# A change to a kernel

A Trainium2 kernel in raw Bass. Each change is traced through the code before it is run; then its result is given, and at the end why.

## The inputs

From the reference program:

~~~python
D_MODEL = 1024
BATCH = 1
SEQ = 256
DEPTH = 2
CHUNK = 64
N_MIXERS = 2
N_ATTN_LAYERS = (DEPTH + 1) // 2
N_REC_LAYERS = DEPTH // 2
N_HEADS = 16
HEAD_DIM = D_MODEL // N_HEADS
LEFT_CHUNKS = 8
BAND_CHUNKS = LEFT_CHUNKS + 1
BAND = BAND_CHUNKS * CHUNK
MAX_REL_DIST = 128
N_REL = 2 * MAX_REL_DIST + 1
NEG_INF = -1e30
D_RNN = D_MODEL
N_RG_BLOCKS = 8
RG_BLOCK = D_RNN // N_RG_BLOCKS
CONV_WIDTH = 4
RG_C = 8.0
D_FF = 4 * D_MODEL
RMS_EPS = 1e-6
DEPTH_2 = 1
N_MEM = 256
EPS = 1e-6
GLA_HEADS = 4
GLA_DK = D_MODEL // (2 * GLA_HEADS)
GLA_DV = D_MODEL // GLA_HEADS
GLA_RANK = 16
GLA_GATE_NORM = 16.0
GLA_CHUNK = 64
DSA_HEADS = 8
DSA_KV_HEADS = 2
DSA_HD = D_MODEL // DSA_HEADS
IDX_HEADS = 8
IDX_DIM = 64
TOPK_MAX = 256
Q_BLOCK = 128
REL_BUCKETS = 32
REL_MAX_DIST = 128
X_HEADS = 4
X_HD = D_MODEL // X_HEADS
N_BRANCH = 3
W_IN_COLS = 11352
_drawn_inputs = setup_inputs
def setup_inputs(seed=0):
    out = dict(first_inputs(seed))
    for name, value in second_inputs(seed + 1).items():
        if name != "x":
            out[name + "_2"] = value
    return out
def setup_inputs(seed=0):
    import zlib
    import numpy as np
    out = dict(_drawn_inputs(seed))
    spreads = {}
    factors = {'rec_b_ga': 21.372,
     'rec_b_gx': 5.686,
     'g_mem_2': 8.0,
     'b_gla_a_2': 8.0,
     'g_gla_2': 8.0,
     'rel_bias_2': 6.223}
    for name, (base, spread) in spreads.items():
        noise = np.random.default_rng([zlib.crc32(name.encode()), seed]).standard_normal(out[name].shape)
        drawn = base * np.exp(spread * noise) if base else spread * noise
        out[name] = __import__('jax').numpy.asarray(drawn.astype(out[name].dtype))
    for name, factor in factors.items():
        out[name] = (out[name] * factor).astype(out[name].dtype)
    return out
~~~

## The kernel

This version passes the check below. Parts that the changes do not touch are left out, as marked.

~~~python
from contextlib import ExitStack
from math import log
import numpy as np
import concourse.bass as bass
from concourse import mybir
P = 128
S = 256
D = 1024
NC = D // P
F32 = mybir.dt.float32
F32R = mybir.dt.float32r
ALU = mybir.AluOpType
ACT = mybir.ActivationFunctionType
AX = mybir.AxisListType.X
RAW, HIS = 5, 3
PITCH = 383
TILE = 2048
# ... lines 18 to 20 left out
VEC = [("norm_mix", 16), ("norm_mlp", 16), ("norm_final", 8), ("rec_b_in", 16), ("rec_conv_w", 32),
       ("rec_conv_b", 8), ("rec_b_ga", 8), ("rec_b_gx", 8), ("rec_a_param", 8), ("rec_b_o", 8),
       ("g_pre_2", 8), ("g_post_2", 8), ("g_mem_2", 8), ("b_gla_a_2", 4), ("g_gla_2", 2)]
VCOL = {}
for _name, _n in VEC:
    VCOL[_name] = sum(n for _, n in VEC[:len(VCOL)])
NV = sum(n for _, n in VEC)
# ... lines 28 to 31 left out
    return out + [(f"w2_{n}", 15)]
def plan():
    out = [("wv", i) for i in range(4)] + [("wk", 0), ("wq", 0)]
    for i in range(1, 4):
        out += [("wk", i), ("wq", i)]
    out += [("wo", i) for i in range(4)] + [("mk", 0)] + mlp_plan(0) + [("mk", 1)]
# ... lines 38 to 45 stand in the diff
    for i in range(4):
        out += [("tg", i), ("wg", i)]
    out += [("tx", 0), ("wx", 0)]
    for i in range(1, 4):
        out += [("tx", i), ("wf", i - 1), ("wx", i)]
    return out + [("wf", 3)]
PLAN = plan()
# ... lines 53 to 55 left out
def build(nc, A, out):
    ctx = ExitStack()
    PE, ACTE, DVE, POOL, SP = nc.tensor, nc.scalar, nc.vector, nc.gpsimd, nc.sync
    def sem(name):
        return Count(ctx.enter_context(nc.semaphore(name)))
    c_hi, c_lo, c_w = sem("hi"), sem("lo"), sem("wdone")
    c_pe, c_act, c_dve, c_pool = sem("pe"), sem("act"), sem("dve"), sem("pool")
    c_raw = [sem(f"raw{i}") for i in range(RAW)]
# ... lines 64 to 68 left out
    def wait(eng, *toks):
        for tok in toks:
            if tok is None:
                continue
            c, n = tok
            if waited.get((id(eng), id(c)), 0) < n:
                waited[(id(eng), id(c))] = n
                eng.wait_ge(c.sem, n)
    def inc(ins, c, k=1):
        c.n += k
        ins.then_inc(c.sem, k)
        return (c, c.n)
    def act(o, i, f, after=(), **k):
        wait(ACTE, *after)
        return inc(ACTE.activation(o, i, f, **k), c_act)
    def dve(op, *a, after=(), **k):
        wait(DVE, *after)
        return inc(op(*a, **k), c_dve)
    def pool(op, *a, after=(), **k):
        wait(POOL, *after)
        return inc(op(*a, **k), c_pool)
    def last_pe(ins):
        return inc(ins, c_pe)
# ... lines 92 to 98 left out
    def place(name, off, free, dt=F32):
        return nc.alloc_sbuf_tensor_at(name, [P] + list(free), dt, offset=off)
    o_raw = region(RAW * 4 * TILE)
    o_hi = region(HIS * 4 * TILE)
    o_slot = [region(8192) for _ in range(15)]
    raw = [place(f"raw_{i}", o_raw + i * 8192, [TILE]) for i in range(RAW)]
    lo = [place(f"lo_{i}", o_raw + i * 8192, [TILE], F32R) for i in range(RAW)]
    hi = [place(f"hi_{i}", o_hi + i * 8192, [TILE], F32R) for i in range(HIS)]
    def slot(name, i, free=(NC, S), dt=F32, off=0):
        return place(name, o_slot[i] + off, free, dt)
    def small(name, free, dt=F32):
# ... lines 110 to 114 left out
    ones = small("ones", [P])
# ... lines 116 to 118 left out
    sq = [small(f"sq{i}", [S]) for i in range(4)]
    rms_t = small("rms_t", [S])
    rstd = small("rstd", [S])
    L = [small(f"L{i}", [512]) for i in range(2)]
    PT = [small(f"PT{i}", [512]) for i in range(2)]
    stat = small("stat", [16, 8])
    o_tmp = region(5 * 1024)
    tmp = [place(f"tmp{i}", o_tmp + 1024 * i, [S]) for i in range(5)]
    epsc = small("epsc", [1])
    dec = small("dec", [4, 4])
# ... lines 129 to 186 stand in the diff
        return w_tok[used[0] - 1]
    def mm3(o, ah, al, bh, bl, start, stop, skip=False):
        PE.matmul(o, ah, bh, start=start, stop=False, skip_group_check=skip)
        PE.matmul(o, ah, bl, start=False, stop=False, skip_group_check=skip)
        return PE.matmul(o, al, bh, start=False, stop=stop, skip_group_check=skip)
    free = [None] * 8
    def block(tile, x, j, b, by_tokens, k):
# ... lines 194 to 199 stand in the diff
                       k == 0, k == NC - 1)
        c = k * 256 + j * 128
        return mm3(o, wh[:, c:c + P], wl[:, c:c + P], xh[:, k, :], xl[:, k, :], k == 0, k == NC - 1)
    def halves(name, i, x, banks, by_tokens):
        tile = []
        def half(j):
            if j == 0:
                tile.append(take(name, i, False))
            wait(PE, free[banks[j]])
            for k in range(NC):
                m = block(tile[0], x, j, banks[j], by_tokens, k)
            return last_pe(m) if j == 0 else give(m)
        return half
    def both(name, i, x, banks, evac, by_tokens, ready):
        tile = take(name, i)
        t = [None, None]
        if ready is None:
            for j in range(2):
                b = banks[j]
                wait(PE, free[b])
                for k in range(NC):
                    m = block(tile, x, j, b, by_tokens, k)
                t = last_pe(m) if j == 0 else give(m)
                free[b] = evac(j, bank[b][:, 0:S], t)
        else:
            wait(PE, free[banks[0]], free[banks[1]])
            for k in range(NC):
                wait(PE, ready[k])
                for j in range(2):
                    m = block(tile, x, j, banks[j], by_tokens, k)
                    if j == 0 and k == NC - 1:
                        t0 = last_pe(m)
            t1 = give(m)
            free[banks[0]] = evac(0, bank[banks[0]][:, 0:S], t0)
            free[banks[1]] = evac(1, bank[banks[1]][:, 0:S], t1)
    def cols(name, i, x, banks, evac, ready=None):
        both(name, i, x, banks, lambda j, ps, t: evac(2 * i + j, ps, t), False, ready)
# ... lines 237 to 243 stand in the diff
            if i == 0:
                wait(PE, free[b])
            for k in range(2):
                c = k * 1024 + j * 128
                m = mm3(bank[b][:, (j % 2) * S:(j % 2 + 1) * S], wh[:, c:c + P], wl[:, c:c + P], xh[:, k, :], xl[:, k, :],
                        i == 0 and k == 0 and j % 2 == 0, i == n - 1 and k == 1, skip=True)
            if i == n - 1 and j % 2:
                done.append(last_pe(m) if j < NC - 1 else give(m))
        if i < n - 1 and part != 0:
            give(m)
        return done
# ... lines 255 to 262 stand in the diff
            free[b] = evac(i, j, ps, t) if by_tokens else evac(2 * i + j, ps, t)
        return [lambda: step(0), lambda: step(1)]
    def load(dst, src):
        return inc(SP.dma_start(dst, src), c_in, 16)
    h = slot("h", 0)
    t_eps = dve(DVE.memset, epsc[:, :], 1e-6)
    t_h = [inc(SP.dma_start(h[:, 2 * j:2 * j + 2, :], A["xT"][:, 2 * j:2 * j + 2, :]), c, 16)
           for j, c in enumerate([c_x0, c_x1, c_x2, c_x3])]
    t_one = inc(SP.dma_start(ones[:, :], A["ones"]), c_one, 16)
    t_vec = inc(SP.dma_start(vec[:, :], A["vec"]), c_vec, 16)
    issue_dma(0)
    issued[0] = 1
# ... lines 275 to 287 left out
    issue_dma(1)
    issued[0] = 2
    t_mem = inc(SP.dma_start(mem[:, :, :], A["memT"]), c_mem, 16)
    while issued[0] < RAW - 1:
        issue_dma(issued[0])
        issued[0] += 1
    sq_read = [None] * 4
    def logs():
        ACTE.preload_act_table_set("natural_log_exp_and_others")
    def mean_square(src, add=None, ready=None, after=(), hooks=()):
        acc, t_src, ts = sq[3], [], {}
        t_acc = None
        alone = 6 if hooks else 4
        def total(j):
            if j == alone:
                wait(PE, free[6])
            wait(PE, ts[j])
            sq_read[j % 3] = last_pe(PE.matmul(bank[6][:, 0:S], ones[:, :], sq[j % 3][:, :], start=j == alone, stop=j == NC - 1))
            if j == 6:
                wait(PE, t_acc)
                sq_read[3] = last_pe(PE.matmul(bank[6][:, 0:S], ones[:, :], acc[:, :], start=False, stop=False))
        for j in range(NC):
            t = ready[j] if ready else None
            if add is not None:
                done, bias = add
                i1 = bank[j // 2][:, (j % 2) * S:(j % 2 + 1) * S]
                if bias is None:
                    t = dve(DVE.tensor_tensor, src[:, j, :], i1, src[:, j, :], ALU.add, after=[done[j // 2]])
                else:
                    t = dve(DVE.scalar_tensor_tensor, out=src[:, j, :], in0=i1, scalar=gain(bias, j),
                            in1=src[:, j, :], op0=ALU.add, op1=ALU.add, after=[done[j // 2]])
                free[j // 2] = t
            t_src.append(t)
            if j == 0:
                t_acc = act(acc[:, :], src[:, j, :], ACT.Square, after=[t, sq_read[3], *after])
                continue
            t = act(sq[j % 3][:, :], src[:, j, :], ACT.Square, after=[t, sq_read[j % 3], *after])
            if j < alone:
                t_acc = pool(POOL.tensor_tensor, acc[:, :], acc[:, :], sq[j % 3][:, :], ALU.add, after=[t, t_acc])
                sq_read[j % 3] = t_acc
            else:
                ts[j] = t
                if not hooks:
                    total(j)
        if hooks:
            hooks[0]()
            total(6)
            total(7)
        t_ms = sq_read[1]
        if hooks:
            hooks[1]()
        else:
            more()
        t = act(rms_t[:, :], bank[6][:, 0:S], ACT.Ln, scale=1.0 / D, bias=epsc[:, 0:1], after=[t_ms, t_eps])
        free[6] = t
        t_r = act(rstd[:, :], rms_t[:, :], ACT.Exp, scale=-0.5, after=[t])
        return t_r, t_src
    def gained(src, name, g0, dst, t_src, after=()):
        return [dve(DVE.tensor_scalar, dst[:, j, :], src[:, j, :], gain(name, g0 + j), None, ALU.mult,
                    after=[t_src[j], *after]) for j in range(NC)]
    GROUPS = [(0, 1), (1, 2), (2, 4), (4, 6), (6, 8)]
    def spread(hg, t_g, x, t_r, after=()):
        xh, xl = x
        ready, t_m = {}, {}
        def product(g):
            a, b = GROUPS[g]
            t_m[g] = dve(DVE.tensor_tensor, hg[:, a:b, :], hg[:, a:b, :], rstd[:, :].unsqueeze(1).to_broadcast([P, b - a, S]),
                         ALU.mult, after=[t_r, *t_g[a:b]])
        product(0)
        for g, (a, b) in enumerate(GROUPS):
            t = act(xh[:, a:b, :], hg[:, a:b, :], ACT.Copy, after=[t_m[g], *after])
            if g + 1 < len(GROUPS):
                product(g + 1)
            t = dve(DVE.tensor_tensor, xl[:, a:b, :], hg[:, a:b, :], xh[:, a:b, :].bitcast(F32), ALU.subtract, after=[t])
            for j in range(a, b):
                ready[j] = t
        return ready
    def norm(src, name, g0, x, hg, add=None, ready=None, fill=None, after=(), hooks=(), preload=True):
# ... lines 366 to 368 left out
        if preload:
            logs()
        t_g = []
        if not hooks:
            flush()
        if ready and src is not hg and hooks:
            t_g = gained(src, name, g0, hg, [ready[j] for j in range(NC)], after)
        t_r, t_src = mean_square(src, add, ready, after, hooks)
        if fill:
            f1 = half(1)
        t_g = t_g or gained(src, name, g0, hg, t_src, after)
        out = spread(hg, t_g, x, t_r, after)
        flush()
        if fill:
            free[banks[0]] = evac(0, bank[banks[0]][:, 0:S], f0)
            free[banks[1]] = evac(1, bank[banks[1]][:, 0:S], f1)
            more()
# ... lines 386 to 390 left out
    tab_dram = A["scratch"]
    def tables():
        wait(PE, t_in)
        PE.matmul(bank[7][0:16, 0:384], relT[:, 0, :], selA[:, 0, :], start=True, stop=False)
        PE.matmul(bank[7][0:16, 0:384], relT[:, 1, :], selA[:, 1, :], start=False, stop=True)
        return last_pe(PE.matmul(bank[3][0:8, 0:384], relB[0:32, :], selB[0:32, :], start=True, stop=True))
# ... lines 397 to 403 stand in the diff
            t = act(Lb[:, a:b], Lb[:, a:b], ACT.Exp, scale=-1.0, bias=st[:, n:n + 1], accum_out=st[:, 2 + n:3 + n],
                    after=[t_max])
        t = dve(DVE.reciprocal, st[:, 4:6], st[:, 2:4], after=[t])
        for n, (a, b) in enumerate(tiles):
            t2 = dve(DVE.tensor_scalar, Lb[:, a:b], Lb[:, a:b], st[:, 4 + n:5 + n], None, ALU.mult, after=[t])
        return t2
    TT = [(0, 256), (256, 384)]
    head_n = [0]
    L_free, PT_free = [None, None], [None, None]
    def scores(qT, kT, sb_):
        wait(PE, free[sb_])
        PE.matmul(bank[sb_][:, 0:256], qT[:, P:S], kT, start=True, stop=True)
        return last_pe(PE.matmul(bank[sb_][:, 256:384], qT[:, 0:P], kT[:, 0:P], start=True, stop=True, skip_group_check=True))
    def soft(t_s, sb_, bias, mask, t_b):
# ... lines 418 to 420 left out
        if mask is None:
            for a, (o, e, c) in enumerate([(0, 256, 0), (256, 384, 128)]):
                t = dve(DVE.tensor_tensor_reduce, out=Lb[:, o:e], in0=bank[sb_][:, o:e], in1=bias[:, c:256], scale=-1.0,
                        scalar=3.4e38, op0=ALU.add, op1=ALU.min, accum_out=st[:, a:a + 1], after=[t_s, t_b, L_free[n % 2]])
            free[sb_] = t
        else:
            for a, (o, e, c) in enumerate([(0, 256, 0), (256, 384, 128)]):
                t = dve(DVE.tensor_tensor, Lb[:, o:e], bank[sb_][:, o:e], bias[:, c:256], ALU.add,
                        after=[t_s, t_b, L_free[n % 2]])
            free[sb_] = t
            for a, (o, e) in enumerate(TT):
                t = dve(DVE.tensor_tensor_reduce, out=Lb[:, o:e], in0=Lb[:, o:e], in1=mask[:, o:e], scale=-1.0,
                        scalar=3.4e38, op0=ALU.add, op1=ALU.min, accum_out=st[:, a:a + 1], after=[t])
        return n, softmax_tail(Lb, TT, None, t, None, st)
    def turn(n, t_p, pb, blocks, width):
# ... lines 436 to 438 left out
        t = last_pe(m)
        L_free[n % 2] = t
        t2 = act(PT[n % 2][:, 0:width], bank[pb][:, 0:width], ACT.Copy, after=[t, PT_free[n % 2]])
        free[pb] = t2
        return t2
    CAUSAL = [(256, 0), (0, 128), (128, 256)]
    def weigh(n, t_t, o, V, lo_, hi_):
        wait(PE, t_t)
        PE.matmul(o, V[:, 0, lo_:hi_], PT[n % 2][:, 0:256], start=True, stop=False)
        t = last_pe(PE.matmul(o[:, P:S], V[:, 1, lo_:hi_], PT[n % 2][:, 256:384], start=False, stop=True))
# ... lines 449 to 451 left out
    v = slot("v", 7, [2, D])
    oh, ol = slot("oh", 10, dt=F32R), slot("ol", 11, dt=F32R)
    def to_v(i, j, ps, t):
        return dve(DVE.tensor_copy, v[:, j, i * 256:(i + 1) * 256], ps, after=[t])
    def to_k(n, ps, t):
        return act(k[:, n, :], ps, ACT.Copy, after=[t])
    q_tok = {}
    def to_q(n, ps, t):
        q_tok[n] = act(q[:, n, :], ps, ACT.Copy, scale=0.125, after=[t])
# ... lines 461 to 465 left out
    free[7], free[3] = t1, t2
    t_tab = []
    for n0, n, tab, c in ((0, 16, tabA, c_tab), (16, 8, tabB, c_tab2)):
        wait(POOL, t2)
        t_tab.append(inc(POOL.dma_start(bass.AP(tab_dram.tensor, n0 * P * PITCH, [[P * PITCH, n], [PITCH, P], [1, PITCH]]),
                                        tab[0:n, 0:PITCH].unsqueeze(1).to_broadcast([n, P, PITCH])), c, 16))
    def toeplitz(dst, row, n, c, t):
# ... lines 473 to 488 stand in the diff
    t = act(z8[:, 0:8], ap_, ACT.Abs)
    t1 = dve(DVE.tensor_scalar, z8[:, 8:16], ap_, -1.0, 0.0, ALU.mult, ALU.max)
    t = act(z8[:, 16:24], z8[:, 0:8], ACT.Exp, scale=-1.0, after=[t])
    t = act(z8[:, 24:32], z8[:, 16:24], ACT.Ln, bias=1.0, after=[t])
    t = dve(DVE.tensor_tensor, z8[:, 32:40], z8[:, 8:16], z8[:, 24:32], ALU.add, after=[t, t1])
# ... lines 494 to 501 stand in the diff
            if i in fills:
                fills[i]()
            if i < n_heads:
                st1[i] = start(i)
            if 1 <= i <= n_heads:
                st2[i - 1] = middle(i - 1, st1[i - 1])
            if 2 <= i:
                end(i - 2, st2[i - 2])
# ... lines 510 to 515 left out
    def a_middle(i, s):
        return s[0], turn(s[0], s[1], 5, CAUSAL, 384)
    def a_end(i, s):
# ... lines 519 to 522 left out
        if i % 2:
            j = i // 2
            t1 = act(oh[:, j, :], bank[7][:, 0:S], ACT.Copy, after=[t])
            o_tok[j] = dve(DVE.tensor_tensor, ol[:, j, :], bank[7][:, 0:S], oh[:, j, :].bitcast(F32), ALU.subtract, after=[t1])
            free[7] = o_tok[j]
    def wo_part(i, part=None, done=None):
        wait(PE, o_tok[2 * i], o_tok[2 * i + 1])
        return rows("wo", i, 4, oh[:, 2 * i:2 * i + 2, :], ol[:, 2 * i:2 * i + 2, :], part, done)
    steps = []
    for i in range(1, 4):
        steps += in_steps("wk", i, x, (6, 3), to_k) + in_steps("wq", i, x, (6, 3), to_q)
    for i in range(3):
        steps += [lambda i=i: wo_part(i, 0), lambda i=i: wo_part(i, 1)]
    pipeline(16, a_start, a_middle, a_end, dict(enumerate(steps)))
    done = wo_part(3)
    mk, mv = slot("mk", 3), slot("mv", 4, [2, D])
    mk_tok, mv_tok = {}, {}
    wait(PE, m_ready[7])
    def mem_fill(name, i, banks=(7, 0)):
        def evac(j, ps, t):
            if name == "mk":
                mk_tok[i] = act(mk[:, 2 * i + j, :], ps, ACT.Copy, after=[t])
                return mk_tok[i]
            mv_tok[i] = act(mv[:, j, i * 256:(i + 1) * 256], ps, ACT.Copy, after=[t])
# ... lines 547 to 552 left out
    def mlp(layer, done, bias, fill):
        ready = norm(h, "norm_mlp", 8 * layer, x, hg, add=(done, bias), fill=fill)
        z_tok, z_free = {}, {}
        def to_z(n, ps, t):
            i, j = n // 2, n % 2
            t1 = act(zr[n % 4][:, :], ps, ACT.Relu, after=[t, z_tok.get(i - 2)])
            t2 = act(zh[i % 3][:, j, :], zr[n % 4][:, :], ACT.Square, after=[t1, z_free.get(i - 3)])
            t3 = dve(DVE.tensor_tensor, zf[n % 4][:, :], zr[n % 4][:, :], zr[n % 4][:, :], ALU.mult, after=[t1])
            z_tok[i] = dve(DVE.tensor_tensor, zl[i % 3][:, j, :], zf[n % 4][:, :], zh[i % 3][:, j, :].bitcast(F32),
                           ALU.subtract, after=[t2, t3, z_free.get(i - 3)])
            return t1
        def down(i):
            wait(PE, z_tok[i])
            d = rows(f"w2_{layer}", i, 16, zh[i % 3], zl[i % 3])
            z_free[i] = w_tok[used[0] - 1]
            return d
        for i in range(17):
            if i < 16:
                cols(f"w1_{layer}", i, x, (4, 5), to_z, ready if i == 0 else None)
# ... lines 572 to 574 left out
    done = mlp(0, done, None, mem_fill("mk", 0))
    ready = norm(h, "norm_mix", 8, x, hg, add=(done, None), fill=mem_fill("mk", 1))
    XW = S + 3
    xbr = place("xbr", o_slot[5], [NC, XW])
# ... lines 579 to 585 left out
    def to_y(n, ps, t):
        n -= 8
        y_tok[n] = act(yb[:, n, :], ps, ACT.Identity if n < 4 else ACT.Gelu_apprx_tanh, bias=gain("rec_b_in", 8 + n), after=[t])
        return y_tok[n]
    def to_x(n, ps, t):
        t1 = act(xbr[:, n, 3:XW], ps, ACT.Identity, bias=gain("rec_b_in", n), after=[t])
        t = dve(DVE.tensor_scalar, xc[:, n, :], xbr[:, n, 0:S], gain("rec_conv_w", n), gain("rec_conv_b", n),
                ALU.mult, ALU.add, after=[t1, t_pad])
        for w in range(1, 4):
            t = dve(DVE.scalar_tensor_tensor, out=xc[:, n, :], in0=xbr[:, n, w:w + S], scalar=gain("rec_conv_w", 8 * w + n),
# ... lines 596 to 652 left out
    free[0] = evac(0, bank[0][:, 0:S], f0)
    recur(6)
    free[1] = evac(1, bank[1][:, 0:S], f1)
    for i in range(4):
        wait(PE, gh_tok[2 * i + 1])
        done = rows("rout", i, 4, gh[:, 2 * i:2 * i + 2, :], gl[:, 2 * i:2 * i + 2, :])
    done = mlp(1, done, "rec_b_o", mem_fill("mk", 3))
# ... lines 660 to 662 left out
    t_r, t_src = mean_square(h, (done, None))
    t_g = gained(h, "norm_final", 0, hg, t_src)
# ... lines 665 to 672 left out
    free[b0] = evac(0, bank[b0][:, 0:S], f0)
    free[b1] = evac(1, bank[b1][:, 0:S], f1)
    ready = norm(h, "g_pre_2", 0, x, hg, ready=t_res, fill=mem_fill("mv", 1), preload=False)
# ... lines 676 to 688 left out
    gq, gk = slot("gq", 12, [4, S]), slot("gk", 12, [4, S], off=4096)
    gv = slot("gv", 13, [2, D])
    gb, kd = slot("gb", 14, [4, S]), slot("kd", 14, [4, S], off=4096)
    wait(ACTE, ready[0])
    t_late = inc(ACTE.dma_start(cm[:, :], A["cm"]), c_late, 16)
    t_late = inc(ACTE.dma_start(up[0:16, :], A["w_gla_a_up_2"][0]), c_late, 16)
    tok = {}
    def keep(name, dst, scale=1.0, base=0):
        def evac(n, ps, t):
            tok[name, n] = act(dst[:, n - base, :], ps, ACT.Copy, scale=scale, after=[t])
            return tok[name, n]
        return evac
    def keep_tokens(name, dst):
        def evac(i, j, ps, t):
            tok[name, i, j] = act(dst[:, j, i * 256:(i + 1) * 256], ps, ACT.Copy, after=[t])
            return tok[name, i, j]
        return evac
    def to_misc(n, ps, t):
        tok["misc", n] = act((ik, low)[n][:, :], ps, ACT.Copy, after=[t])
        return tok["misc", n]
    cols("misc", 0, x, (4, 5), to_misc, ready)
    t_T2 = toeplitz(T2[:, :, :], 16, 8, c_toep2, t_tab[1])
    for i in range(2):
        cols("iq", i, x, (4, 5), keep("iq", iq))
# ... lines 713 to 715 left out
    t = last_pe(m)
    t_iw = dve(DVE.tensor_scalar, iw[:, :, :].rearrange("p a b -> p (a b)"), bank[6][:, 0:64], 8 ** -0.5, 64 ** -0.5,
               ALU.mult, ALU.mult, after=[t])
    free[6] = t_iw
    score = {"t": None}
    rl_free = [None, None]
    def index_head(i):
# ... lines 723 to 726 left out
        t = last_pe(PE.matmul(bank[b][:, 256:384], iq[r:r + 64, i // 2, 0:P], ik[r:r + 64, 0:P], start=True, stop=True,
                              skip_group_check=True))
        t = act(rl[i % 2][:, :], bank[b][:, 0:384], ACT.Relu, after=[t, rl_free[i % 2]])
        free[b] = t
        ts = []
        for j, (a, e) in ((1, TT[0]), (0, TT[1])):
            w = iw[:, j, 16 + i:17 + i]
            if i == 0:
                ts.append(dve(DVE.tensor_scalar, sc[:, a:e], rl[0][:, a:e], w, None, ALU.mult, after=[t, t_iw]))
            else:
                ts.append(dve(DVE.scalar_tensor_tensor, out=sc[:, a:e], in0=rl[i % 2][:, a:e], scalar=w, in1=sc[:, a:e],
                              op0=ALU.mult, op1=ALU.add, after=[t, score["t"]]))
        score["t"] = rl_free[i % 2] = ts[-1]
    def top8(r):
        t = score["t"]
        src = sc if r == 0 else wk_
        ts = [dve(DVE.max, mx8[:, j, :], src[:, a:e], after=[t]) for j, (a, e) in enumerate(TT)]
        for j, (a, e) in enumerate(TT):
            t = dve(DVE.match_replace, wk_[:, a:e], mx8[:, j, :], src[:, a:e], TAKEN, after=[ts[j]])
# ... lines 746 to 748 left out
    cols("dk", 0, x, (4, 5), keep("dk", dk))
    for i in range(4, 8):
        index_head(i)
    score["t"] = dve(DVE.tensor_tensor, sc[:, :], sc[:, :], cm[:, :], ALU.add, after=[score["t"], t_late])
    toks("dv", 0, x, (4, 5), keep_tokens("dv", dv))
    top8(0)
    for i in range(4):
        cols("dq", i, x, (4, 5), keep("dq", dq, scale=128 ** -0.5))
        top8(1 + i)
    for i in (2, 3):
        m2 = mem_fill("mv", i)
        toks("mv", i, (mh, ml), (4, 5), lambda i_, j, ps, t: m2[2](j, ps, t))
        top8(3 + i)
    for i in range(2):
        cols("gq", i, x, (4, 5), keep("gq", gq))
        if i == 0:
            top8(7)
# ... lines 766 to 773 stand in the diff
        b = 6 + n % 2
# ... lines 775 to 781 stand in the diff
        t = act(w[:, :], w[:, :], ACT.Ln, bias=1.0, after=[t])
        t = dve(DVE.scalar_tensor_tensor, out=u[:, :], in0=u[:, :], scalar=0.0, in1=w[:, :], op0=ALU.min, op1=ALU.subtract,
                after=[t])
# ... lines 785 to 791 stand in the diff
            op1=ALU.mult, after=[tok["gq", n]])
        t = dve(DVE.tensor_tensor, kd[:, n, :], gk[:, n, :], en[:, :], ALU.mult, after=[t1, tok["gk", n]])
# ... lines 794 to 812 stand in the diff
        return soft(scores(dq[:, i, :], dk[:, i // 4, :], 4), 4, T2[:, i, :], mask, t_T2)
    y = {}
    def d_end(i, s):
        wait(PE, free[7])
        c = (i // 4) * 128
        t = weigh(s[0], s[1], bank[7][:, 0:S], dv, c, c + 128)
        o = tmp[i % 2]
        t = dve(DVE.tensor_tensor, o[:, :], bank[7][:, 0:S], sz[:, i, :], ALU.mult, after=[t, tok["dz", i], y.get(("d", i - 2))])
        free[7] = tok["sz free", i] = t
        t1 = act(yh[:, i, :], o[:, :], ACT.Copy, after=[t])
        y["d", i] = dve(DVE.tensor_tensor, yl[:, i, :], o[:, :], yh[:, i, :].bitcast(F32), ALU.subtract, after=[t1])
# ... lines 824 to 833 stand in the diff
    at = [slot(f"at{i}", 9, [2, P], off=1024 * i) for i in range(2)]
    ktT = [slot(f"ktT{i}", 9, [2, P], off=2048 + 1024 * i) for i in range(2)]
    st = [slot(f"st{i}", 9, [256], off=4096 + 1024 * i) for i in range(3)]
    gms = slot("gms", 14, [4, S])
    gdone, g_head, ms_t = {}, {}, {}
    def g_first(n):
        A_, K_ = at[n % 2], ktT[n % 2]
        wait(PE, e_t[n], free[0])
        for j in range(2):
            m = PE.matmul(bank[0][:, j * P:(j + 1) * P], kd[:, n, j * P:(j + 1) * P], gq[:, n, j * P:(j + 1) * P],
                          start=True, stop=True, skip_group_check=True)
        t = last_pe(m)
        t_at = dve(DVE.tensor_tensor, A_[:, :, :], bank[0][:, 0:S].rearrange("p (a b) -> p a b", a=2),
                   gmask[:, :].unsqueeze(1).to_broadcast([P, 2, P]), ALU.mult, after=[t, gdone.get(n - 2)])
        free[0] = t_at
        wait(PE, free[1])
        for j in range(2):
            m = PE.transpose(bank[1][:, j * P:(j + 1) * P], gk[:, n, j * P:(j + 1) * P], ident[:, :])
        t = last_pe(m)
        t_k = act(K_[:, :, :], bank[1][:, 0:S].rearrange("p (a b) -> p a b", a=2), ACT.Copy, after=[t, gdone.get(n - 2)])
        free[1] = t_k
        g_head[n] = (t_at, t_k)
    def g_states(n):
        K_ = ktT[n % 2]
        wait(PE, g_head[n][1], free[2], free[3])
        for c in range(3):
            r, j = (c % 2) * 64, c // 2
            m = PE.matmul(bank[2 + c % 2][:, j * 256:j * 256 + 256], K_[r:r + 64, j, :],
                          gv[r:r + 64, j, n * 256:(n + 1) * 256], start=True, stop=True, skip_group_check=True)
        t_u = last_pe(m)
        t = dve(DVE.tensor_copy, st[0][:, :], bank[2][:, 0:256], after=[t_u, gdone.get(n - 1)])
        t = dve(DVE.scalar_tensor_tensor, out=st[1][:, :], in0=st[0][:, :], scalar=dec[:, n, 1:2], in1=bank[3][:, 0:256],
                op0=ALU.mult, op1=ALU.add, after=[t])
        free[3] = t
        t = dve(DVE.scalar_tensor_tensor, out=st[2][:, :], in0=st[1][:, :], scalar=dec[:, n, 2:3], in1=bank[2][:, 256:512],
                op0=ALU.mult, op1=ALU.add, after=[t])
        free[2] = t
        g_head[n] += (t,)
    def g_second(n):
        A_ = at[n % 2]
        t_at, _, t_st = g_head[n]
        wait(PE, t_at, t_st)
        ts = []
        for m_ in range(2):
# ... lines 878 to 880 left out
            for j in range(2):
                PE.matmul(bank[b][:, j * P:(j + 1) * P], gv[:, j, c0:c0 + P], A_[:, j, :], start=j == 0, stop=False,
                          skip_group_check=True)
            for c in range(1, 4):
                m = PE.matmul(bank[b][:, c * 64:c * 64 + 64], st[c - 1][:, m_ * P:(m_ + 1) * P], gq[:, n, c * 64:c * 64 + 64],
                              start=False, stop=True, skip_group_check=True)
            gdone[n] = last_pe(m)
            free[b] = act(og[:, 2 * n + m_, :], bank[b][:, 0:S], ACT.Copy, after=[gdone[n]])
            ts.append(act(sq[m_][:, :], og[:, 2 * n + m_, :], ACT.Square, after=[free[b], sq_read[m_]]))
        t = pool(POOL.tensor_tensor, sq[2][:, :], sq[0][:, :], sq[1][:, :], ALU.add, after=[*ts, sq_read[2]])
        sq_read[0] = sq_read[1] = t
        return t
    def g_third(n, t):
        wait(PE, t, free[2])
        sq_read[2] = last_pe(PE.matmul(bank[2][:, 0:S], ones[:, :], sq[2][:, :], start=True, stop=True))
        free[2] = ms_t[n] = act(gms[:, n, :], bank[2][:, 0:S], ACT.Copy, after=[sq_read[2]])
    m_tok = {}
    def to_g(n, ps, t):
        tok["g", n] = act(tmp[3 + n % 2][:, :], ps, ACT.Sigmoid, after=[t, m_tok.get(n - 2), m_tok.get(n + 6)])
        return tok["g", n]
    def to_m(first):
        def evac(n, ps, t):
            if first:
                m_tok[n] = dve(DVE.tensor_tensor, merged[:, n, :], ps, tmp[3 + n % 2][:, :], ALU.mult, after=[t, tok["g", n]])
                return m_tok[n]
            t = dve(DVE.tensor_tensor, tmp[n % 2][:, :], ps, tmp[3 + n % 2][:, :], ALU.mult, after=[t, tok["g", n], m_tok.get(n - 2)])
            m_tok[n] = dve(DVE.tensor_tensor, merged[:, n, :], merged[:, n, :], tmp[n % 2][:, :], ALU.add, after=[t])
# ... lines 908 to 910 left out
    wait(PE, y["d", 7], tok["gv", 3, 1])
    for n in range(4):
        g_first(n)
        cols("ta", n, x, (4, 5), to_g)
# ... lines 915 to 917 left out
        cols("wd", n, Y, (6, 7), to_m(True))
# ... lines 919 to 923 left out
    dsa_done = w_tok[used[0] - 1]
    cols("xz", 0, x, (4, 5), to_zx)
# ... lines 926 to 928 left out
    logs()
    t_gr = act(gms[:, :, :], gms[:, :, :], ACT.Ln, scale=1.0 / 256, bias=epsc[:, 0:1], after=[ms_t[3]])
    t_gr = act(gms[:, :, :], gms[:, :, :], ACT.Exp, scale=-0.5, after=[t_gr])
    def g_out(i):
        w = tmp[i % 2]
        t = dve(DVE.scalar_tensor_tensor, out=w[:, :], in0=og[:, i, :], scalar=gain("g_gla_2", i % 2), in1=gms[:, i // 2, :],
                op0=ALU.mult, op1=ALU.mult, after=[t_gr, y.get(("g", i - 2))])
        t = dve(DVE.tensor_tensor, w[:, :], w[:, :], sz[:, i, :], ALU.mult, after=[t, tok["gz", i]])
        t1 = act(yh[:, i, :], w[:, :], ACT.Copy, after=[t, dsa_done])
        y["g", i] = dve(DVE.tensor_tensor, yl[:, i, :], w[:, :], yh[:, i, :].bitcast(F32), ALU.subtract,
                        after=[t1, dsa_done])
    def x_start(i):
        wait(PE, free[4], tok["xq", 2 * i + 1])
        for j, c in ((1, 0), (0, 256)):
            for k_ in range(2):
                m = PE.matmul(bank[4][:, c:c + 256], xq[:, 2 * i + k_, j * P:(j + 1) * P], mk[:, 2 * i + k_, :],
                              start=k_ == 0, stop=k_ == 1, skip_group_check=True)
        t = last_pe(m)
# ... lines 947 to 949 left out
        t = dve(DVE.tensor_scalar, Lb[:, :], bank[4][:, :], -1.0, None, ALU.mult, after=[t, L_free[n % 2]])
        free[4] = t
# ... lines 952 to 955 left out
    def x_end(i, s):
        n, t_t = s
        wait(PE, t_t)
        for m_ in range(2):
# ... lines 960 to 963 left out
            t = last_pe(PE.matmul(bank[b][:, 0:S], mv[:, 1, c:c + P], PT[n % 2][:, 256:512], start=False, stop=True))
            PT_free[n % 2] = t
            free[b] = y["x", 2 * i + m_] = act(ox[:, 2 * i + m_, :], bank[b][:, 0:S], ACT.Copy, after=[t])
# ... lines 967 to 970 left out
    steps = []
    for i in range(1, 4):
        steps += in_steps("xz", i, x, (2, 3), to_zx)
    pipeline(4, x_start, x_middle, x_end, dict(enumerate(steps)))
    t_zx = act(zx[:, :, :], zx[:, :, :], ACT.Silu, after=[tok["zx", 7], y["x", 7]])
    def x_out(a):
        b = a + 2
        t = dve(DVE.tensor_tensor, ox[:, a:b, :], ox[:, a:b, :], zx[:, a:b, :], ALU.mult, after=[t_zx, y["x", 7]])
# ... lines 979 to 987 stand in the diff
    f_tok = {}
    def last_in(n):
        t1 = act(fh[:, n, :], merged[:, n, :], ACT.Copy, after=[m_tok[n]])
        f_tok[n] = dve(DVE.tensor_tensor, fl[:, n, :], merged[:, n, :], fh[:, n, :].bitcast(F32), ALU.subtract, after=[t1])
    def last_rows(i):
        wait(PE, f_tok[2 * i + 1])
        return rows("wf", i, 4, fh[:, 2 * i:2 * i + 2, :], fl[:, 2 * i:2 * i + 2, :])
    for n in range(4):
        cols("tx", n, x, (4, 5), to_g)
        if n:
            last_rows(n - 1)
        wait(PE, y["x2"])
        cols("wx", n, (xh2, xl2), (6, 7), to_m(False))
        last_in(2 * n)
# ... lines 1002 to 1019 stand in the diff
    wait(SP, t_out)
    ctx.close()
def bucket(d):
    if d < 16:
        return d
    return min(31, 16 + int(log(d / 16) / log(8) * 16))
def constants():
# ... lines 1027 to 1037 left out
    return {
        "selA": selA, "selB": selB, "ones": np.ones((P, P), f), "ident": np.eye(P, dtype=f),
# ... lines 1040 to 1043 left out
def by_cols(w):
    return np.ascontiguousarray(w.reshape(NC, P, -1, 256).transpose(2, 1, 0, 3)).reshape(-1, P, TILE)
def by_rows(w):
    return np.ascontiguousarray(w.reshape(-1, 2, P, D).transpose(0, 2, 1, 3)).reshape(-1, P, TILE)
def feature(x):
    return np.ascontiguousarray(x.T.reshape(NC, P, S).transpose(1, 0, 2))
def kernel(**inputs):
# ... lines 1051 to 1055 left out
    gq, gk, gv, ga, gz, dq, dk, dv, iq, ik, iw, dz, xq, xz, ta, tg, tx = [win[:, cuts[i]:cuts[i + 1]] for i in range(17)]
    misc = np.concatenate([ik, ik, ga, iw, np.zeros((D, 104), win.dtype)], axis=1)
    arrays = {
        "wv": by_cols(qkv[:, 2 * D:]), "wk": by_cols(qkv[:, D:2 * D]), "wq": by_cols(qkv[:, :D]),
# ... lines 1060 to 1062 left out
        "gq": by_cols(gq), "gk": by_cols(gk), "gv": by_cols(gv), "dz": by_cols(dz), "ta": by_cols(tg), "wd": by_cols(a["w_dsa_out_2"][0]),
        "xq": by_cols(xq), "gz": by_cols(gz), "tg": by_cols(ta), "wg": by_cols(a["w_gla_out_2"][0]),
        "mk": by_cols(a["w_mem_kv_2"][0][:, :D]), "mv": by_cols(a["w_mem_kv_2"][0][:, D:]), "xz": by_cols(xz),
# ... lines 1066 to 1068 left out
        "vec": np.ascontiguousarray(np.concatenate([a[n].reshape(-1, P) for n, _ in VEC]).T),
# ... lines 1070 to 1075 left out
    out = nc.dram_tensor("out_0", (D, S), F32, kind="ExternalOutput").ap()
    build(nc, A, out)
    r = _run(nc, [{f"in_{n}": v for n, v in arrays.items()}], core_ids=[0])
    return np.ascontiguousarray(r.results[0]["out_0"].T).reshape(1, S, D)
~~~

## The check

Each version is built for the chip and then run in the instruction-level simulator with its race detector on. The run must end, and the outputs must be finite and agree with the reference within bounds. A version can fail by a data race, a semaphore race, a deadlock, NaN or inf, wrong values, a read of memory that it has not written, or a refusal by the build. The simulator fills memory that was never written with NaN and refuses most reads of bytes that still belong to an earlier tile. The race detector takes semaphore waits and drains, with what follows from them, as order. Queue order serves between TensorE's matmuls and transposes, except in the row-tile case below; on another engine it does not order a compute instruction's write after an earlier compute instruction's read, whatever the distance. It also counts as data races, when nothing orders them, two engines on one PSUM bank and 32-partition quadrant, reads included; two matmuls from different row tiles of one tiling mode into one bank and quadrant; and two Pool instructions in which different Q7 cores both read or both write the same 16 partitions, the cores being counted from each operand's start partition. A wait on an engine's compute instruction covers its earlier compute instructions. Most reads of SBUF or PSUM bytes last written under another tensor's name are refused, padding included.

## Change 1, to the kernel above

~~~diff
--- before.py
+++ after.py
@@ -38,8 +38,8 @@
     out += [("rin", i) for i in range(8)] + [("mk", 2)] + [("rout", i) for i in range(4)]
     out += [("mk", 3)] + mlp_plan(1) + [("mv", 0), ("mv", 1)]
     out += [("misc", 0), ("iq", 0), ("iq", 1), ("dk", 0), ("dv", 0)] + [("dq", i) for i in range(4)] + [("mv", 2), ("mv", 3)]
-    out += [("gq", 0), ("gq", 1), ("gk", 0), ("gk", 1)] + [("gv", i) for i in range(4)]
-    out += [("dz", i) for i in range(4)] + [("xq", i) for i in range(4)] + [("gz", i) for i in range(4)]
+    out += [("gq", 0), ("gq", 1), ("gk", 0), ("gk", 1)] + [("gv", i) for i in range(3)]
+    out += [("dz", i) for i in range(4)] + [("gv", 3)] + [("xq", i) for i in range(4)] + [("gz", i) for i in range(4)]
     for i in range(4):
         out += [("ta", i), ("wd", i)]
     out += [("xz", i) for i in range(4)]
@@ -129,58 +129,66 @@
     bank = [ctx.enter_context(nc.psum_tensor(f"bank{i}", [P, 512], F32)) for i in range(8)]
     def gain(name, j):
         return vec[:, VCOL[name] + j:VCOL[name] + j + 1]
-    issued, cut, used = [0], [0], [0]
+    issued, used = [0], [0]
     hi_tok, lo_tok, raw_tok, w_tok = {}, {}, {}, {}
     def issue_dma(u):
         name, i = PLAN[u]
         if u >= RAW:
             wait(SP, w_tok[u - RAW])
         raw_tok[u] = inc(SP.dma_start(raw[u % RAW][:, :], A[name][i]), c_raw[u % RAW], 16)
-    def cut_hi(u):
+    def piece(x, g):
+        return x[:, (g % 2) * (TILE // 2):(g % 2 + 1) * (TILE // 2)]
+    def cut_hi():
+        g = len(hi_tok)
+        u = g // 2
+        if issued[0] == u:
+            issue_dma(u)
+            issued[0] += 1
         if u >= HIS:
             wait(ACTE, w_tok[u - HIS])
         wait(ACTE, raw_tok[u])
-        hi_tok[u] = inc(ACTE.activation(hi[u % HIS][:, :], raw[u % RAW][:, :], ACT.Copy), c_hi)
-    def cut_lo(u):
-        r, h, l = raw[u % RAW], hi[u % HIS], lo[u % RAW]
-        wait(DVE, hi_tok[u])
-        lo_tok[u] = inc(DVE.tensor_tensor(l[:, :], r[:, :], h[:, :].bitcast(F32), ALU.subtract), c_lo)
+        hi_tok[g] = inc(ACTE.activation(piece(hi[u % HIS], g), piece(raw[u % RAW], g), ACT.Copy), c_hi)
+    def cut_lo():
+        g = len(lo_tok)
+        u = g // 2
+        wait(DVE, hi_tok[g])
+        lo_tok[g] = inc(DVE.tensor_tensor(piece(lo[u % RAW], g), piece(raw[u % RAW], g), piece(hi[u % HIS], g).bitcast(F32),
+                                          ALU.subtract), c_lo)
+    def flush():
+        while len(lo_tok) < len(hi_tok):
+            cut_lo()
+    def more():
+        while len(hi_tok) < 2 * min(used[0] + HIS, len(PLAN)):
+            cut_hi()
+    def ahead(n):
+        while len(hi_tok) < 2 * n:
+            cut_hi()
+        flush()
     def advance():
-        t = used[0]
-        while issued[0] < min(t + RAW, len(PLAN)):
+        while issued[0] < min(used[0] + RAW, len(PLAN)):
             issue_dma(issued[0])
             issued[0] += 1
-        while cut[0] <= min(t, len(PLAN) - 1):
-            cut_hi(cut[0])
-            cut[0] += 1
-        while len(lo_tok) < cut[0]:
-            cut_lo(len(lo_tok))
+        flush()
         more()
+    def advance_half():
+        while issued[0] < min(used[0] + RAW, len(PLAN)):
+            issue_dma(issued[0])
+            issued[0] += 1
+        if len(lo_tok) < len(hi_tok):
+            cut_lo()
+        if len(hi_tok) < 2 * min(used[0] + HIS, len(PLAN)):
+            cut_hi()
     def take(name, i, run=True):
         t = used[0]
         assert PLAN[t] == (name, i), (PLAN[t], name, i)
         if run:
             advance()
-        while len(lo_tok) <= t:
-            cut_lo(len(lo_tok))
-        wait(PE, lo_tok[t])
+        while len(hi_tok) < 2 * t + 2:
+            cut_hi()
+        while len(lo_tok) < 2 * t + 2:
+            cut_lo()
+        wait(PE, lo_tok[2 * t])
         return hi[t % HIS], lo[t % RAW]
-    def ahead(n):
-        while cut[0] < n:
-            cut_hi(cut[0])
-            cut[0] += 1
-        while len(lo_tok) < n:
-            cut_lo(len(lo_tok))
-    def flush():
-        while len(lo_tok) < cut[0]:
-            cut_lo(len(lo_tok))
-    def more():
-        while cut[0] < min(used[0] + HIS, len(PLAN)):
-            while issued[0] <= cut[0]:
-                issue_dma(issued[0])
-                issued[0] += 1
-            cut_hi(cut[0])
-            cut[0] += 1
     def give(ins):
         w_tok[used[0]] = inc(ins, c_w)
         used[0] += 1
@@ -194,6 +202,8 @@
         wh, wl = tile
         xh, xl = x
         o = bank[b][:, 0:S]
+        if k == NC // 2:
+            wait(PE, lo_tok[2 * used[0] + 1])
         if by_tokens:
             r = slice(j * P, (j + 1) * P)
             return mm3(o, xh[:, k, r], xl[:, k, r], wh[:, k * 256:(k + 1) * 256], wl[:, k * 256:(k + 1) * 256],
@@ -237,7 +247,10 @@
     def toks(name, i, x, banks, evac, ready=None):
         both(name, i, x, banks, lambda j, ps, t: evac(i, j, ps, t), True, ready)
     def rows(name, i, n, xh, xl, part=None, done=None):
-        wh, wl = take(name, i, part != 1)
+        if part is not None:
+            advance_half()
+        wh, wl = take(name, i, part is None)
+        wait(PE, lo_tok[2 * used[0] + 1])
         done = done or []
         for j in range(NC) if part is None else range(4 * part, 4 * part + 4):
             b = j // 2
@@ -255,8 +268,7 @@
     def in_steps(name, i, x, banks, evac, by_tokens=False):
         half = halves(name, i, x, banks, by_tokens)
         def step(j):
-            if j == 0:
-                advance()
+            advance_half()
             t = half(j)
             b = banks[j]
             ps = bank[b][:, 0:S]
@@ -397,7 +409,6 @@
     t_tm = []
     ready = norm(h, "norm_mix", 0, x, hg, ready=[t_h[j // 2] for j in range(NC)],
                  hooks=[lambda: None, lambda: (t_tm.append(tables()), ahead(1))])
-    ahead(2)
     def softmax_tail(Lb, tiles, mx, t_max, src_neg, st):
         t = t_max
         for n, (a, b) in enumerate(tiles):
@@ -473,16 +484,17 @@
         wait(POOL, t)
         return inc(POOL.dma_start(dst, bass.AP(tab_dram.tensor, row * P * PITCH + 127, [[PITCH - 1, P], [P * PITCH, n], [1, 256]])),
                    c, 16)
+    ahead(2)
     toks("wv", 0, x, (4, 5), to_v, ready)
     T = place("T", o_slot[8], [16, 256])
     mg = place("mg", o_slot[13], [NC, S])
     m_ready = norm(mem, "g_mem_2", 0, (mh, ml), mg, ready=[t_mem] * NC, preload=False,
-                   hooks=[lambda: toks("wv", 1, x, (4, 5), to_v), lambda: (toks("wv", 2, x, (4, 5), to_v), flush())])
+                   hooks=[lambda: toks("wv", 1, x, (0, 1), to_v), lambda: (toks("wv", 2, x, (4, 5), to_v), flush(), more())])
     wait(POOL, t_tab[1], toeplitz(T[:, :, :], 0, 16, c_toep, t_tab[0]))
     t_T = inc(POOL.memset(T[0:64, :, 192:256], NEG), c_pool)
     gw = slot("gw", 14, [2, NC, P])
     t_gw = inc(POOL.dma_start(gw[:, :, :, :], A["gatew"]), c_gw, 16)
-    toks("wv", 3, x, (4, 5), to_v)
+    toks("wv", 3, x, (0, 1), to_v)
     sp_ = small("sp_", [16])
     ap_ = vec[:, VCOL["rec_a_param"]:VCOL["rec_a_param"] + 8]
     z8 = tmp[3]
@@ -494,8 +506,8 @@
     t = dve(DVE.tensor_scalar, sp_[:, 0:8], z8[:, 32:40], 8.0, None, ALU.mult, after=[t])
     t_sp = dve(DVE.tensor_scalar, sp_[:, 8:16], z8[:, 32:40], -8.0, None, ALU.mult)
     cols("wk", 0, x, (4, 5), to_k)
-    cols("wq", 0, x, (4, 5), to_q)
-    wait(PE, free[4], free[5], (c_dve, c_dve.n))
+    cols("wq", 0, x, (0, 1), to_q)
+    wait(PE, free[4], free[0], (c_dve, c_dve.n))
     def pipeline(n_heads, start, middle, end, fills):
         st1, st2 = {}, {}
         for i in range(n_heads + 2):
@@ -766,8 +778,6 @@
     mask = sc
     t = dve(DVE.tensor_scalar, sc[:, :], wk_[:, :], -3.2e38, NEG, ALU.is_gt, ALU.mult, after=[score["t"]])
     t_mask = dve(DVE.tensor_tensor, sc[:, :], sc[:, :], cm[:, :], ALU.min, after=[t])
-    for i in range(2):
-        cols("gk", i, x, (4, 5), keep("gk", gk))
     wait(PE, t_late)
     g_t, e_t = {}, {}
     def decay_sum(n):
@@ -775,7 +785,7 @@
         u, w = tmp[n % 2], tmp[2 + n % 2]
         wait(PE, free[b])
         t = last_pe(PE.matmul(bank[b][:, 0:S], up[0:16, n * P:(n + 1) * P], low[0:16, :], start=True, stop=True))
-        t = act(u[:, :], bank[b][:, 0:S], ACT.Identity, bias=gain("b_gla_a_2", n), after=[t, g_t.get(n - 2)])
+        t = act(u[:, :], bank[b][:, 0:S], ACT.Identity, bias=gain("b_gla_a_2", n), after=[t, e_t.get(n - 2)])
         free[b] = t
         t = act(w[:, :], u[:, :], ACT.Abs, after=[t])
         t = act(w[:, :], w[:, :], ACT.Exp, scale=-1.0, after=[t])
@@ -785,7 +795,7 @@
         g_t[n] = dve(DVE.tensor_tensor_scan, gb[:, n, :], reset[:, :], u[:, :], 0.0, ALU.mult, ALU.add, after=[t])
     def decayed(n):
         ep, en = tmp[n % 2], tmp[2 + n % 2]
-        t = act(ep[:, :], gb[:, n, :], ACT.Exp, scale=1.0 / 16, after=[g_t[n], g_t[3], e_t.get(n - 2)])
+        t = act(ep[:, :], gb[:, n, :], ACT.Exp, scale=1.0 / 16, after=[g_t[n]])
         t1 = act(en[:, :], gb[:, n, :], ACT.Exp, scale=-1.0 / 16)
         t2 = dve(DVE.tensor_copy, dec[:, n, :], ep[:, 63:S:64], after=[t])
         dve(DVE.scalar_tensor_tensor, out=gq[:, n, :], in0=gq[:, n, :], scalar=128 ** -0.5, in1=ep[:, :], op0=ALU.mult,
@@ -794,19 +804,22 @@
         e_t[n] = dve(DVE.tensor_tensor, gk[:, n, :].rearrange("p (c t) -> p c t", c=4),
                      kd[:, n, :].rearrange("p (c t) -> p c t", c=4), dec[:, n, :].unsqueeze(2).to_broadcast([P, 4, 64]),
                      ALU.mult, after=[t, t2])
+    cols("gk", 0, x, (4, 5), keep("gk", gk))
     logs()
-    for i in range(4):
-        toks("gv", i, x, (4, 5), keep_tokens("gv", gv))
-        decay_sum(i)
+    cols("gk", 1, x, (0, 1), keep("gk", gk))
+    decay_sum(0)
+    for i in range(3):
+        toks("gv", i, x, (0, 1) if i % 2 else (4, 5), keep_tokens("gv", gv))
+        decay_sum(i + 1)
+        decayed(i)
     def to_sz(name):
         def evac(n, ps, t):
             tok[name, n] = act(sz[:, n, :], ps, ACT.Silu, after=[t, tok.get(("sz free", n))])
             return tok[name, n]
         return evac
+    decayed(3)
     for i in range(4):
-        decayed(i)
-    for i in range(4):
-        cols("dz", i, x, (4, 5), to_sz("dz"))
+        cols("dz", i, x, (4, 5) if i % 2 else (0, 1), to_sz("dz"))
     xq = slot("xq", 6)
     def d_start(i):
         wait(PE, tok["dq", i], tok["dk", i // 4])
@@ -824,10 +837,10 @@
     wait(DVE, t_mask)
     wait(PE, tok["dv", 0, 0], tok["dv", 0, 1])
     logs()
-    steps = []
+    steps = in_steps("gv", 3, x, (6, 3), keep_tokens("gv", gv), True)
     for i in range(4):
         steps += in_steps("xq", i, x, (6, 3), keep("xq", xq, scale=1.0 / 16))
-    pipeline(8, d_start, a_middle, d_end, {2 + i: f for i, f in enumerate(steps)})
+    pipeline(8, d_start, a_middle, d_end, dict(enumerate(steps)))
     for i in range(4):
         cols("gz", i, x, (4, 5), to_sz("gz"))
     og = slot("og", 7)
@@ -979,9 +992,9 @@
         t1 = act(xh2[:, a:b, :], ox[:, a:b, :], ACT.Copy, after=[t])
         y["x2"] = dve(DVE.tensor_tensor, xl2[:, a:b, :], ox[:, a:b, :], xh2[:, a:b, :].bitcast(F32), ALU.subtract,
                       after=[t1, y["g", 7]])
-    wait(PE, y["g", 7])
     for n in range(4):
         cols("tg", n, x, (4, 5), to_g)
+        wait(PE, y["g", 7])
         cols("wg", n, Y, (6, 7), to_m(False))
         x_out(2 * n)
     fh, fl = slot("fh", 6, dt=F32R), slot("fl", 7, dt=F32R)
@@ -1002,18 +1015,23 @@
         last_in(2 * n + 1)
     done = last_rows(3)
     res = slot("res", 9)
-    t_cp = []
+    part = [bank[j // 2][:, (j % 2) * S:(j % 2 + 1) * S] for j in range(NC)]
+    ts, t_g = [], []
+    logs()
     for j in range(NC):
-        t_cp.append(dve(DVE.tensor_copy, res[:, j, :], bank[j // 2][:, (j % 2) * S:(j % 2 + 1) * S], after=[done[j // 2]]))
-    logs()
-    t_r, _ = mean_square(res, ready=t_cp)
+        ts.append(act(sq[j % 4][:, :], part[j], ACT.Square, after=[done[j // 2], sq_read[j % 4]]))
+        t_g.append(dve(DVE.tensor_scalar, res[:, j, :], part[j], gain("g_post_2", j), None, ALU.mult, after=[done[j // 2]]))
+        if j == 0:
+            wait(PE, free[6])
+        wait(PE, ts[j])
+        sq_read[j % 4] = last_pe(PE.matmul(bank[6][:, 0:S], ones[:, :], sq[j % 4][:, :], start=j == 0, stop=j == NC - 1))
+    t = act(rms_t[:, :], bank[6][:, 0:S], ACT.Ln, scale=1.0 / D, bias=epsc[:, 0:1], after=[sq_read[3]])
+    t_r = act(rstd[:, :], rms_t[:, :], ACT.Exp, scale=-0.5, after=[t])
     outT = out.rearrange("(j p) s -> p j s", p=P)
-    t_g = gained(res, "g_post_2", 0, res, t_cp, after=[t_r])
-    for a in range(0, NC, 2):
-        b = a + 2
-        t = dve(DVE.tensor_tensor, res[:, a:b, :], res[:, a:b, :], rstd[:, :].unsqueeze(1).to_broadcast([P, 2, S]), ALU.mult,
-                after=[t_r, *t_g[a:b]])
-        t = dve(DVE.tensor_tensor, res[:, a:b, :], res[:, a:b, :], h[:, a:b, :], ALU.add, after=[t])
+    for a, b, op, eng in ((0, 2, dve, DVE), (6, 7, pool, POOL), (2, 4, dve, DVE), (4, 6, dve, DVE), (7, 8, pool, POOL)):
+        t = op(eng.tensor_tensor, res[:, a:b, :], res[:, a:b, :], rstd[:, :].unsqueeze(1).to_broadcast([P, b - a, S]), ALU.mult,
+               after=[t_r, *t_g[a:b]])
+        t = op(eng.tensor_tensor, res[:, a:b, :], res[:, a:b, :], h[:, a:b, :], ALU.add, after=[t])
         wait(SP, t)
         t_out = inc(SP.dma_start(outT[:, a:b, :], res[:, a:b, :]), c_out, 16)
     assert used[0] == len(PLAN)
~~~

### Trace

1. The hunks in order.
- `plan()`: `gv` 3 moves behind the four `dz` tiles.
- Weight staging: `cut` goes. `hi_tok`/`lo_tok` count half tiles of 1024 columns through `piece`. `advance_half` is new.
- `block`: an extra PE wait at `k == NC // 2`. `rows`: waits for both halves, and `advance_half` for parts.
- `in_steps`: `advance_half` on both steps.
- `ahead(2)` moves to just before `wv` 0.
- `wv` 1, `wv` 3 and `wq` 0 go to banks 0 and 1. The PE wait becomes `free[4], free[0]`.
- `decay_sum`/`decayed`: new waits on `tmp[0..3]`, with the two interleaved among `gk` and `gv`. `dz` alternates banks (0,1) and (4,5).
- `gv` 3 becomes pipeline steps 0 and 1 on banks 6 and 3.
- `wait(PE, y["g", 7])` moves behind `tg`.
- Tail: Square on ACT and gain on DVE straight from banks 0-3, sums in bank 6, closing adds split over DVE and POOL.

2. Can the half-tile cutter index a token that does not exist, or wait for ever? `cut_hi` takes g = `len(hi_tok)`, u = g // 2. At g = 0, u = 0 and `issued` is already 1 or more. In the middle, with used = 20, `more` runs while `len(hi_tok) < 46`, so u is at most 22 and `w_tok[u - HIS]` is at most `w_tok[19]`, which exists. `issue_dma(u)` needs `w_tok[u - 5]`, older still. At the end `min(..., len(PLAN))` stops it. `cut_lo` needs `hi_tok[g]`; `take` first fills hi to 2t+2, `advance_half` tests the lengths, and `flush` is bounded by hi. Every wait names an instruction already emitted, so no cycle can form.

3. Does PE read a half before its lo exists? A column tile puts k at columns k*256, so k = 0..3 lie in the first 1024 and k = 4..7 in the second. `take` waits `lo_tok[2 * t]`; `block` waits `lo_tok[2 * used[0] + 1]` at k = 4. `used[0]` moves only in `give`, after the last block of j = 1, so the index is right for both j. In `halves`, half 0 carries both waits and half 1 follows on the same PE queue. In `rows`, k covers columns 0-1023 and 1024-2047, and both halves are waited for up front.

4. `raw` and `lo` share bytes. Does a half-written buffer mix names? `cut_lo` g writes only `piece(lo, g)` and reads the same columns of `raw`, which still carry the DMA's write; the other half stays `raw` until its own `cut_lo`. A new DMA to the slot waits `w_tok[u - RAW]`. Closed by `piece`.

5. Banks 0 and 1 in the early part. The order is `wv` 0 (4,5), 1 (0,1), 2 (4,5), 3 (0,1), `wk` 0 (4,5), `wq` 0 (0,1). `both` waits `free[b]` before each and stores the evacuation. `rows` for `wo` waits `free[b]` at i = 0, so its start on banks 0-3 is ordered. The new wait `free[0]` is the evacuation of q chunk 0; ACT completion covers the earlier k evacuations. Chunk 1 of q (`free[1]`) is not covered by it. `to_q` stores `q_tok[n]`, but `a_start` is left out, so whether it waits on that token is not visible. No failure is shown on printed lines.

6. `decay_sum` and `decayed` share `tmp[n%2]` and `tmp[2+n%2]`. The order is sum 0; sum 1, decayed 0; sum 2, decayed 1; sum 3, decayed 2; decayed 3.
- decayed 0 overwrites `tmp[0]` and `tmp[2]` after `g_t[0]`, the last DVE reader of sum 0.
- sum 2 overwrites them after `e_t[0]`. Its `after=[t, t2]` waits the kd op, which covers the earlier gq op and the copy into `dec`.
- decayed 2 waits `g_t[2]`; sum 3 waits `e_t[1]`; decayed 3 waits `g_t[3]`.

The dropped `g_t[3]` guarded the old order only. `gk` chunks 0-3 are all produced before decayed 0 and are waited for by `tok["gk", n]`. These orders hold.

7. `gv` 3 as steps. `in_steps` gives two, plus eight for `xq`, making ten; `pipeline(8, ...)` runs i = 0..9, so each is taken, and `xq` keeps places 2..9. The plan order matches `take`'s assert: gv 0-2, dz 0-3, gv 3, xq. The consumer still has `wait(PE, y["d", 7], tok["gv", 3, 1])`, which covers j = 0 on ACT too.

8. The moved `y["g", 7]`: `tg` reads `x` and its Sigmoid writes `tmp[3]`/`tmp[4]`, guarded by `m_tok.get(n + 6)`; `g_out` uses `tmp[0]`/`tmp[1]`. `wg`, which reads Y, still comes after the wait, and `to_m` writes `tmp[0]` behind that PE token. Safe.

9. The tail. `part[j]` is bank j // 2, columns (j % 2)*256 onward, over all 128 partitions. For j = 0:
`ts.append(act(sq[j % 4][:, :], part[j], ACT.Square, after=[done[j // 2], ...` — ACT reads bank 0.
`t_g.append(dve(DVE.tensor_scalar, res[:, j, :], part[j], ..., after=[done[j // 2]]))` — DVE reads bank 0.
Is one ordered after the other? Both wait `done[0]` and nothing else that links them: the DVE line does not name `ts[0]`, and ACT's other wait, `sq_read[0]`, is a PE token.
For j = 1 it is the same two engines on bank 0, columns 256-511. For j = 4, ACT waits `sq_read[0]`, which follows `ts[0]` through PE; DVE has no part in that chain. For j = 7 both touch bank 3 after `done[3]`. So on each of the four banks an ACT read and a DVE read share all four quadrants unordered.
The Trainium skill's PSUM page states that two different engines on one bank and quadrant at once collide, ScalarE read with VectorE read included, even at disjoint columns. The check counts it as a data race. The removed lines had only DVE read those banks; the squares then came from `res` in SBUF. Elsewhere the evacuation order is explicit, as in `a_end`, where the subtract has `after=[t1]`.

10. The rest of the tail. `sq[j % 4]` is rewritten after `sq_read[j % 4]`; bank 6 is waited for through `free[6]`; the Ln waits `sq_read[3]`, the j = 7 sum. POOL works on SBUF operands only (`res`, `rstd`, `h`), and each product waits `t_r` and its `t_g`. Pieces 0-2, 6-7, 2-4, 4-6 and 7-8 cover all eight chunks.

11. Weighing: the staging, decay and plan changes close on their own tokens, apart from the unseen `a_start`. The unordered ACT and DVE reads of banks 0-3 in the final normalisation are met on every schedule, since no wait chain links them, and both engines are released by the same PE token. The forecast is a data race on a PSUM bank.

Verdict before the run: it fails with a data race (chance of passing: 5 in 100).

### Result

The version failed with a data race.

~~~text
PsumBankConflict: PSUM bank conflict (core 0): Activation READ(bank0) and the earlier DVE READ(bank0) both use PSUM bank 0, partitions 0-31, and nothing orders them: the earlier instruction is DVE instruction #1093 and engine Activation is only synchronized with DVE instructions through #1091.
Prior Instruction I-13383 : DVE TensorScalarPtr out=[dt.float32@res_13373_set+256:[[2048, 128], [1, 256]]] in=[dt.float32@bank0_set+256:[[512, 128], [1, 256]], dt.float32@vec_62_set+137:[[158, 128], [1, 1]]] op0=AluOpType.mult reverse0=False op1=AluOpType.bypass reverse1=False apply_transpose=False is_tensor_scalar_addr=False is_scalar_tensor_tensor=False is_tensor_tensor_scan=False negate_second_output=False  update:S[dve]++1
Current Instruction I-13377 : ACT Activation wait:S[pool]>=54 out=[dt.float32@sq0_67_set:[[256, 128], [1, 256]]] in=[dt.float32@bank0_set:[[512, 128], [1, 256]], 0, 1, 0] func=ActivationFunctionType.Square  update:S[act]++1
~~~

## Trying a fix

Step 9 found it. The current line is ACT's Square for j = 0 on `bank0`; the earlier one is the j = 1 gain, `bank0_set+256`, DVE #1093, beyond ACT's #1091. So both gains of a bank need to follow both its squares, not each its own.

~~~diff
--- before.py
+++ after.py
@@ -1021,5 +1021,7 @@
     for j in range(NC):
         ts.append(act(sq[j % 4][:, :], part[j], ACT.Square, after=[done[j // 2], sq_read[j % 4]]))
-        t_g.append(dve(DVE.tensor_scalar, res[:, j, :], part[j], gain("g_post_2", j), None, ALU.mult, after=[done[j // 2]]))
+        if j % 2:
+            t_g += [dve(DVE.tensor_scalar, res[:, c, :], part[c], gain("g_post_2", c), None, ALU.mult, after=[ts[j]])
+                    for c in (j - 1, j)]
         if j == 0:
             wait(PE, free[6])
~~~

At odd j both gains of the bank wait for `ts[j]`, which covers the square of j - 1 and, through ACT's own wait, `done[j // 2]`. ACT then moves to another bank, so no pair stays open. `t_g` keeps eight entries in order, and no square waits for a gain, so no cycle forms. The closing DVE and POOL adds wait for `t_r` and their gains. What remains is a fault hidden behind the first, in those adds or in a left-out line. Chance of passing: 88 in 100.

The patched version passed the check.

The run confirms that ordering each bank's gains after its odd Square removes the reported conflict and that no further fault shows; the patched version was not run on a chip. The patch cures the fault. "need to follow both its squares" is too strong: another order that links every Square and gain of a bank would also do. The patch gives up the overlap of a bank's gains with its Squares, which is the overlap that the rule forbids. The squares and gains still read PSUM directly.

## Why change 1 failed

Reads of one PSUM bank and 32-partition quadrant by ACT and DVE need an order between them, even at disjoint columns. This is the check's rule, and the Trainium skill's PSUM page agrees. Before the change only DVE read banks 0 to 3 in the tail, and the Squares read `res`. A chip would be harmed when the reads overlap: the page gives a `PSUM_COLLISION` error and mostly wrong data.

The trace in hindsight. Step 9 decided it and found the real cause. It paired equal j, while the reported pair crosses chunks, but its bank and quadrant argument covers that pair.

One statement in step 9 is false: "ACT's other wait, `sq_read[0]`, is a PE token". At j = 0 it is the Pool token left by `g_second`, and the message prints `S[pool]>=54`. At j = 4 it is a PE token, as stated.

Step 5 left `a_start` open because its lines are left out. The patched version leaves that part alone and passes, which settles the doubt for the check.

To carry over. When a change makes ACT read a PSUM bank and 32-partition quadrant that DVE also reads, look for a wait, direct or through a chain, that orders one read after the other, across every column slice of that bank; a shared wait on the matmul does not order the two reads.
